# A change to a kernel

A Trainium2 kernel in raw Bass. Each change is traced through the code before it is run; then its result is given, and at the end why.

## The inputs

From the reference program:

~~~python
D_MODEL = 1024
BATCH = 1
SEQ = 512
DEPTH = 1
HEAD_DIM = 64
NA_HEADS = 8
NA_WIDTH = NA_HEADS * HEAD_DIM
NA_ROWS = 8
NA_COLS = 16
GRID_W = 64
DIL_PAIRS = ((128, 1), (512, 4), (2048, 16))
NB_GROUPS = len(DIL_PAIRS)
NB_HEADS_PER_GROUP = 4
NB_HEADS = NB_GROUPS * NB_HEADS_PER_GROUP
NB_WIDTH = NB_HEADS * HEAD_DIM
ALIBI_MAX_EXP = 8.0
LOCAL_QBLOCK = 64
D_FF = 2816
N_IN = 3 * NA_WIDTH + 3 * NB_WIDTH + 2 * D_MODEL
NORM_EPS = 1e-6
ATTN_SCALE = HEAD_DIM ** -0.5
DEPTH_2 = 2
CHUNK = 64
Q_BLOCK = 128
N_MIXERS = 4
GW = D_MODEL // N_MIXERS
HG = GW // HEAD_DIM
CG = GW // HG
DQ = HEAD_DIM // 2
RW_DECAY_RANK = 32
RW_A_RANK = 32
RW_GATE_RANK = 64
RW_GN_EPS = 64e-5
SG_CHUNK = 128
FFN_CONV = 3
ROPE_THETA = 10000.0
EPS = 1e-6
NEG_INF = -1e30
A_SIZES = [GW, GW, GW, RW_DECAY_RANK, RW_A_RANK, RW_GATE_RANK]
B_SIZES = [GW, GW, GW]
C_SIZES = [GW, GW]
D_SIZES = [GW, GW, GW, HG]
GROUP_COLS = [sum(A_SIZES), sum(B_SIZES), sum(C_SIZES), sum(D_SIZES)]
def setup_inputs(seed=0):
    out = dict(first_inputs(seed))
    for name, value in second_inputs(seed + 1).items():
        if name != "x":
            out[name + "_2"] = value
    return out
def setup_inputs(seed=0):
    import zlib
    import numpy as np
    out = dict(_drawn_inputs(seed))
    spreads = {}
    factors = {'ffn2_post_g': 3.532,
     'ada_b_2': 2.67,
     'norm1_g_2': 4.674,
     'norm2_g_2': 4.237,
     'rw_w0_2': 4.168,
     'rw_w_up_2': 4.879,
     'rw_a0_2': 8.0,
     'rw_k_k_2': 200.0,
     'rw_k_a_2': 8.0,
     'rw_ln_g_2': 64.0,
     'rw_ln_b_2': 200.0,
     'df_lam_q1_2': 43.882,
     'df_lam_k1_2': 42.815,
     'df_lam_q2_2': 8.0,
     'df_lam_k2_2': 64.0,
     'df_q_g_2': 8.0,
     'df_k_g_2': 8.0,
     'df_sub_g_2': 200.0,
     'sg_b_2': 23.163,
     'sg_ln_g_2': 35.69,
     'sg_ln_b_2': 64.0,
     'fx_q_g_2': 67.842,
     'fx_k_g_2': 65.933,
     'fx_f_b_2': 34.454,
     'ffn_conv_b_2': 22.806}
    for name, (base, spread) in spreads.items():
        noise = np.random.default_rng([zlib.crc32(name.encode()), seed]).standard_normal(out[name].shape)
        drawn = base * np.exp(spread * noise) if base else spread * noise
        out[name] = jnp.asarray(drawn.astype(out[name].dtype))
    for name, factor in factors.items():
        out[name] = (out[name] * factor).astype(out[name].dtype)
    return out
~~~

## The kernel

This version passes the check below. Parts that the changes do not touch are left out, as marked.

~~~python
from contextlib import ExitStack, contextmanager
import numpy as np
import concourse.bass as bass
from concourse import mybir
F32 = mybir.dt.float32
F32R = mybir.dt.float32r
ALU = mybir.AluOpType
ACT = mybir.ActivationFunctionType
AX = mybir.AxisListType
P = 128
T = 512
NT = T // P
D = 1024
KD = D // P
# ... lines 15 to 25 left out
class Counts:
# ... lines 27 to 40 left out
    def mark(self, sem, name):
        self.value[sem] = self.value.get(sem, PRIME) + 1
        self.names[self.scope + name] = (sem, self.value[sem])
        if self.stream:
            self.names[self.scope + self.of(self.stream, self.now, name)] = (sem, self.value[sem])
        return self.sems[sem], 1
    def done(self, name, back=0):
        if not self.known or back > self.now:
            return self.sems["pe"], PRIME
        full = self.scope + name
        if self.stream:
            turn = self.scope + self.of(self.stream, self.now - back, name)
            full = turn if turn in self.known else full
        sem, value = self.known[full if full in self.known else name]
        return self.sems[sem], value
    def mine(self, sem):
        return self.sems[sem], self.value.get(sem, PRIME)
# ... lines 58 to 60 left out
def by_time(x, n):
    return x[:, n * P:n * P + P]
# ... lines 63 to 81 left out
class Machine:
    def __init__(self, nc, ctx, m):
# ... lines 84 to 88 left out
        sem = lambda n: ctx.enter_context(nc.semaphore(n))
# ... lines 90 to 93 left out
        self.const_landed, self.mats_landed = sem("columns_landed"), sem("matrices_landed")
# ... lines 95 to 98 left out
        self.bank = [ctx.enter_context(nc.psum_tensor(f"bank{b}", [P, 512], F32)) for b in range(8)]
# ... lines 100 to 108 left out
        self.sq = self.alias("h_squares", [P, KD, T], F32, self.places["h_hi"])
# ... lines 110 to 143 left out
        for i in range(first, s.passes if after is None else after):
            self.m.turn(s.name, i)
            for j in range(s.body):
                one(i, j)
        self.m.turn("", 0)
    def act_hi(self, act, s, i, j, layer=0):
        slot = (s.first + j) % RAW
        act.wait_ge(self.landed[slot], s.turn(i, j, layer) * 16 + 16)
        act.wait_ge(self.chunk_done, s.number(i, j, layer) + (PRIME + 1 - HI))
        act.activation(self.whi[slot][:, :], self.raw[slot][:, :], ACT.Copy).then_inc(self.hi_made, 1)
    def pool_stream(self, pool, s, layer=0, part=None, head=0):
        def one(i, j):
            kt = s.chunks[j][3]
            slot, lo = (s.first + j) % RAW, (s.first + j) % LO
            pool.wait_ge(self.hi_made, s.number(i, j, layer) + (PRIME + 1))
            pool.wait_ge(self.chunk_done, s.number(i, j, layer) + (PRIME + 1 - LO))
            pool.tensor_tensor(self.wlo[lo][:, 0:kt * P], self.raw[slot][:, 0:kt * P],
                               self.whi[slot][:, 0:kt * P].bitcast(F32), ALU.subtract).then_inc(self.lo_made, 1)
        if part is not None:
            for j in part:
                one(0, j)
        else:
            for j in range(head, s.body):
                one(0, j)
            self.run(pool, s, one, 1)
    def chunk_ready(self, eng, s, i, j, layer=0):
        eng.wait_ge(self.chunk_done, s.number(i, j, layer) + (PRIME + 1))
    def pe_tile(self, pe, s, j, k, bank, hi, lo, first, last):
        wh, wl = self.whi[(s.first + j) % RAW], self.wlo[(s.first + j) % LO]
        b = slice(k * P, k * P + P)
        pe.matmul(bank[:, :], wh[:, b], hi[:, k, :], start=first, stop=False)
        pe.matmul(bank[:, :], wh[:, b], lo[:, k, :], start=False, stop=False)
        return pe.matmul(bank[:, :], wl[:, b], hi[:, k, :], start=False, stop=last)
    def pe_part(self, pe, s, j, bank, hi, lo, part, parts):
        at = [KD * n // parts for n in (part, part + 1)]
        if part == 0:
            pe.wait_ge(self.lo_made, s.number(0, j, 0) + (PRIME + 1))
        for k in range(*at):
            ins = self.pe_tile(pe, s, j, k, bank, hi, lo, k == 0, k == KD - 1)
        if part == parts - 1:
            ins.then_inc(self.chunk_done, 1)
    def pe_chunk(self, pe, s, i, j, bank, hi, lo, layer=0, first=True, last=True, tiles=None, order=None, amid=None):
        order = range(s.chunks[j][3]) if order is None else order
        pe.wait_ge(self.lo_made, s.number(i, j, layer) + (PRIME + 1))
        for n, k in enumerate(order):
            if amid is not None and n == len(order) // 2:
                amid()
            if tiles is not None:
                for name in [tiles(k)] if isinstance(tiles(k), str) else tiles(k):
                    pe.wait_ge(*self.m.done(name))
            ins = self.pe_tile(pe, s, j, k, bank, hi, lo, first and n == 0, last and n == len(order) - 1)
        ins.then_inc(self.chunk_done, 1)
    def pe_two(self, pe, s, banks, hi, lo, layer, tiles, lag=3):
        for k in range(KD + lag):
            if k < KD:
                if k == 0:
                    pe.wait_ge(self.lo_made, s.number(0, 0, layer) + (PRIME + 1))
                pe.wait_ge(*self.m.done(tiles(k)))
                ins = self.pe_tile(pe, s, 0, k, banks[0], hi, lo, k == 0, k == KD - 1)
                if k == KD - 1:
                    ins.then_inc(self.chunk_done, 1)
            if k >= lag:
                if k == lag:
                    pe.wait_ge(self.lo_made, s.number(0, 1, layer) + (PRIME + 1))
                ins = self.pe_tile(pe, s, 1, k - lag, banks[1], hi, lo, k == lag, k == KD + lag - 1)
        ins.then_inc(self.chunk_done, 1)
    def rms_act(self, act, nm, src, ready, sq=None, landed=None):
        m, sq = self.m, self.sq if sq is None else sq
        for k in range(KD):
            if ready is not None:
                act.wait_ge(*m.done(ready(k)))
            if landed is not None and k % 2 == 0:
                act.wait_ge(landed[k // 2], 16)
            if k == 0:
                act.activation(self.tmp[2][:, 0:1], self.eps, ACT.Sqrt).then_inc(*m.mark("act", f"{nm}.table"))
            act.activation(sq[:, k, :], src[:, k, :], ACT.Square).then_inc(*m.mark("act", f"{nm}.sq{k}"))
        act.wait_ge(*m.done(f"{nm}.sum{KD - 1}"))
        act.activation(self.tmp[2][:, 0:P], self.bank[7][:, 0:P], ACT.Sqrt, bias=self.eps, scale=1.0 / D).then_inc(*m.mark("act", f"{nm}.std"))
    def rms_pe(self, pe, nm, sq=None):
        m, sq = self.m, self.sq if sq is None else sq
# ... lines 224 to 232 stand in the diff
        if k == 0:
            pe.wait_ge(self.mats_landed, 16)
        for t in range(NT):
            x = pe.matmul(self.bank[7][32 * t:32 * t + 32, 0:P], self.ones[:, 0:32], by_time(sq[:, k, :], t),
                          start=k == 0, stop=k == KD - 1)
        x.then_inc(*m.mark("pe", f"{nm}.sum{k}"))
    def spread_pe(self, pe, nm):
        m = self.m
        pe.wait_ge(*m.done(f"{nm}.rows"))
        for t in range(NT):
            row = self.ident[:, 32 * t:32 * t + 1].to_broadcast([P, P])
            x = pe.matmul(by_time(self.bank[6], t), row, self.tmp[3][:, 0:P], start=True, stop=True)
        x.then_inc(*m.mark("pe", f"{nm}.rstd"))
    def rms_dve(self, dve, nm):
        m = self.m
        dve.wait_ge(*m.done(f"{nm}.std"))
        dve.reciprocal(self.tmp[3][:, 0:P], self.tmp[2][:, 0:P]).then_inc(*m.mark("dve", f"{nm}.rows"))
        dve.wait_ge(*m.done(f"{nm}.rstd"))
    def post_dve(self, dve, nm, gain, half, h=None, h_gain=None):
        m = self.m
        self.rms_dve(dve, nm)
        for k in range(KD + 1):
            if k < KD:
                t = self.tmp[4 + k % 4]
                dve.scalar_tensor_tensor(t[:, :], self.f[:, k, :], gain(k), self.bank[6][:, :], ALU.mult, ALU.mult).then_inc(*m.mark("dve", f"{nm}.t{k}"))
                dve.wait_ge(*m.done(f"{nm}.t{k}"))
                dve.scalar_tensor_tensor(self.x[:, k, :], t[:, :], half, self.x[:, k, :], ALU.mult, ALU.add).then_inc(*m.mark("dve", f"{nm}.x{k}"))
            if h is not None and k:
                self.bare_lo(dve, h, h_gain, k - 1)
        dve.wait_ge(*m.mine("dve"))
    def halve_dve(self, dve, nm, columns):
        dve.tensor_scalar(columns, columns, 0.5, None, ALU.mult).then_inc(*self.m.mark("dve", f"{nm}.halved"))
        dve.wait_ge(*self.m.done(f"{nm}.halved"))
    def shared_post_dve(self, dve, nm, gain, h=None, h_gain=None):
        m = self.m
        self.rms_dve(dve, nm)
        for k in range(KD + 2):
            if k < KD:
                t = self.tmp[4 + k % 4]
                if k >= 4 and k % 2:
                    dve.wait_ge(*m.done(f"{nm}.x{k - 4}"))
                dve.scalar_tensor_tensor(t[:, :], self.f[:, k, :], gain(k), self.bank[6][:, :], ALU.mult, ALU.mult).then_inc(*m.mark("dve", f"{nm}.t{k}"))
                if k % 2 == 0:
                    dve.wait_ge(*m.done(f"{nm}.t{k}"))
                    dve.tensor_tensor(self.x[:, k, :], t[:, :], self.x[:, k, :], ALU.add).then_inc(*m.mark("dve", f"{nm}.x{k}"))
            if h is not None and k >= 2:
                dve.wait_ge(*m.done(f"{nm}.x{k - 2}"))
                self.bare_lo(dve, h, h_gain, k - 2)
        dve.wait_ge(*m.mine("dve"))
        dve.wait_ge(*m.done(f"{nm}.x{KD - 1}"))
    def shared_post_pool(self, pool, nm):
        m = self.m
        for k in range(1, KD, 2):
            pool.wait_ge(*m.done(f"{nm}.t{k}"))
            pool.tensor_tensor(self.x[:, k, :], self.tmp[4 + k % 4][:, :], self.x[:, k, :], ALU.add).then_inc(*m.mark("pool", f"{nm}.x{k}"))
    def bare_lo(self, dve, nm, gain, k):
        dve.wait_ge(*self.m.done(f"{nm}.hh{k}"))
        dve.scalar_tensor_tensor(self.hl[:, k, :], self.x[:, k, :], gain(k), self.hh[:, k, :].bitcast(F32), ALU.mult, ALU.subtract).then_inc(*self.m.mark("dve", f"{nm}.h{k}"))
    def bare_act(self, act, nm, ready, gain, following, landed=None, weights=None):
        m = self.m
        for k in range(KD):
            if ready is not None:
                act.wait_ge(*m.done(ready(k)))
            if weights is not None and k == 0:
                self.act_hi(act, weights, 0, 0)
            if landed is not None and k % 2 == 0:
                act.wait_ge(landed[k // 2], 16)
            act.activation(self.hh[:, k, :], self.x[:, k, :], ACT.Copy, scale=gain(k)).then_inc(*m.mark("act", f"{nm}.hh{k}"))
            if weights is not None and k == 2:
                self.act_hi(act, weights, 0, 1)
        self.act_hi(act, following, 0, 2)
        self.first_squares_act(act, nm)
    def first_squares_act(self, act, nm):
        for k in range(KD):
            act.activation(self.first_squares[:, k, :], self.x[:, k, :], ACT.Square).then_inc(*self.m.mark("act", f"{nm}.sq{k}"))
    def turned_act(self, act, nm, ready, gain, following, source, target):
        m = self.m
        for k in range(KD):
            act.wait_ge(*m.done(ready(k)))
            act.activation(target(self.hh[:, k, :]), source(self.x[:, k, :]), ACT.Copy, scale=gain(k)).then_inc(*m.mark("act", f"{nm}.hh{k}"))
# ... lines 313 to 320 left out
    def bare_std_act(self, act, nm):
        m = self.m
        act.wait_ge(*m.done(f"{nm}.sum{KD - 1}"))
        act.activation(self.tmp[2][:, 0:P], self.bank[7][:, 0:P], ACT.Sqrt, bias=self.eps, scale=1.0 / D).then_inc(*m.mark("act", f"{nm}.std"))
    def bare_factor_dve(self, dve, nm, factor=None, source=lambda x: x, target=lambda x: x):
# ... lines 326 to 329 left out
    def token_factor_pe(self, pe, nm, factor):
        m = self.m
        pe.wait_ge(*m.done(f"{nm}.factor"))
        for c, order in enumerate((by_time, by_class)):
# ... lines 334 to 341 left out
    def pre_dve(self, dve, nm, gain, source=lambda x: x, target=lambda x: x):
# ... lines 343 to 352 left out
    def pre_act(self, act, nm, source=lambda x: x, target=lambda x: x):
# ... lines 354 to 377 left out
        self.pair, self.keys, self.at, self.wide, self.bank, self.bank_at = pair, keys, at, wide, bank, bank_at
# ... lines 379 to 382 left out
class PairAttention:
    def __init__(self, mc, nm, units, q, k, v, z, pt, turned, o_banks, evac, q_ready, v_ready, hi, lo, staged, table):
        self.mc, self.nm, self.units = mc, nm, units
# ... lines 386 to 395 left out
        mc, m, nm, units = self.mc, self.mc.m, self.nm, self.units
# ... lines 397 to 411 left out
        mc, m, nm, units = self.mc, self.mc.m, self.nm, self.units
# ... lines 413 to 457 left out
    def turn_out(self, eng, mine, n):
        mc, m, nm = self.mc, self.mc.m, self.nm
        for name, by, bank, dst, src, pars in self.evac:
            if by != mine:
# ... lines 462 to 467 left out
            if mine == "act":
# ... lines 469 to 472 left out
        mc, m, nm = self.mc, self.mc.m, self.nm
# ... lines 474 to 481 left out
        mc, m, nm = self.mc, self.mc.m, self.nm
# ... lines 483 to 498 left out
    def rows_dve(self, dve, n):
        mc, m, nm = self.mc, self.mc.m, self.nm
# ... lines 501 to 503 left out
        for par in range(2):
# ... lines 505 to 507 left out
            for k, (first, last, table, scale) in enumerate(u.sums):
# ... lines 509 to 513 left out
                dve.tensor_tensor_reduce(self.z[n % 3][:, par, p.at:p.at + w],
                                         mc.bank[p.bank[par]][:, p.bank_at:p.bank_at + w], table(par), scale[par], 3e38,
                                         ALU.add, ALU.min, low[:, c:c + 1]).then_inc(
                                             *m.mark("dve", f"{nm}.z{n}.{par}"))
            if len(u.sums) == 2:
                dve.wait_ge(*m.mine("dve"))
# ... lines 520 to 522 left out
        mc, m, nm = self.mc, self.mc.m, self.nm
# ... lines 524 to 531 left out
    def dve(self, dve, begun):
# ... lines 533 to 540 left out
        dve.wait_ge(*m.mine("dve"))
    def pool(self, pool):
        mc, m, nm = self.mc, self.mc.m, self.nm
# ... lines 544 to 556 left out
    def done(self):
        return [f"{self.nm}.lo{self.count - 1}", f"{self.nm}.hi{self.count - 1}"]
class Project:
    def __init__(self, mc, stream, hi, lo, ready, put, order=lambda j, x: x, scale=lambda j: 1.0, blocks=False, tiles=None, factor=None, norm=None, begun=0):
        self.tiles, self.factor, self.norm, self.begun = tiles, factor, norm, begun
        self.mc, self.s, self.hi, self.lo, self.ready, self.put = mc, stream, hi, lo, ready, put
# ... lines 563 to 588 left out
    def empty(self, eng, mine, layer):
        s, mc, m = self.s, self.mc, self.mc.m
        def one(i, j):
            if mine == "act":
                mc.act_hi(eng, s, i, j + AHEAD, layer)
            dst, by = self.put(i, j)
            if by != mine:
# ... lines 596 to 606 left out
            elif mine == "act":
# ... lines 608 to 617 left out
    def done(self):
        return [f"{self.s.name}.out{j}" for j in range(self.s.body)]
class ProjectTokens:
    def __init__(self, mc, stream, hi, lo, ready, v, groups, second=(), factor=None, between={}):
        self.factor, self.between = factor, between
        self.mc, self.s, self.hi, self.lo, self.ready, self.v, self.groups = mc, stream, hi, lo, ready, v, groups
        self.second = second
    def pe(self, pe, layer=0):
        s, mc, m = self.s, self.mc, self.mc.m
# ... lines 627 to 647 left out
    def empty(self, eng, mine, layer):
        s, mc, m = self.s, self.mc, self.mc.m
        for b0, j0, j1, wide, at, order in self.groups:
            for j in range(j0, j1):
                if mine == "act":
# ... lines 653 to 658 left out
            for n in range(NT):
# ... lines 660 to 664 left out
                if mine == "act" and n % 2 == 0:
                    eng.activation(dst, src, ACT.Copy, scale=factor).then_inc(*m.mark("act", f"{s.name}.out{b0 + n}"))
                elif mine == "dve" and n % 2:
# ... lines 668 to 672 left out
    def done(self):
        return [f"{self.s.name}.out{g[0] + n}" for g in self.groups for n in range(NT)]
class LayerProject(Project):
# ... lines 676 to 689 left out
        s, mc, m, b = self.s, self.mc, self.mc.m, self.block
# ... lines 691 to 699 left out
    def dve(self, dve, layer):
        s, mc, m, b = self.s, self.mc, self.mc.m, self.block
        for j in range(s.body):
            if j < 7:
                dve.wait_ge(*m.done(f"{s.name}.now{j}"))
                dve.scalar_tensor_tensor(b.pj[:, j, 1:T], mc.bank[j % 4][:, 0:T - 1], b.col("mu", j), b.pj[:, j, 1:T], ALU.mult, ALU.add).then_inc(*m.mark("dve", f"{s.name}.out{j}"))
# ... lines 706 to 709 left out
class LayerTokens:
    def __init__(self, mc, stream, ready, block):
        self.mc, self.s, self.ready, self.block = mc, stream, ready, block
    def pe(self, pe, layer):
        s, mc, m = self.s, self.mc, self.mc.m
        mc.need(pe, *self.ready)
        def product(out, j, n, i, per, wide, k):
            wh, wl = mc.whi[(s.first + j) % RAW], mc.wlo[(s.first + j) % LO]
            b = slice(i * wide, i * wide + wide)
            hi, lo = by_time(mc.hh[:, k, :], n), by_time(mc.hl[:, k, :], n)
# ... lines 720 to 739 left out
        s, mc, m, v = self.s, self.mc, self.mc.m, self.block.v3
# ... lines 741 to 752 left out
    def dve(self, dve, layer):
        s, mc, m, v = self.s, self.mc, self.mc.m, self.block.v3
# ... lines 755 to 764 left out
        dve.wait_ge(*m.mine("dve"))
# ... lines 766 to 769 left out
    def done(self):
        return [f"{self.s.name}.out{n}" for n in range(6)]
class Modulation:
    def __init__(self, mc, nm, first, ready, ada):
        self.mc, self.nm, self.first, self.ready, self.ada = mc, nm, first, ready, ada
        self.begun = False
    def sp(self, sp, i):
        mc, m = self.mc, self.mc.m
# ... lines 778 to 783 left out
    def dve(self, dve, i, j):
        mc, m = self.mc, self.mc.m
# ... lines 786 to 789 left out
        if j == 3:
            dve.wait_ge(*m.mine("dve"))
            dve.tensor_copy(mc.mod_all[:, i * 4 + self.first:i * 4 + self.first + 4], mc.ada_sum[:, :]).then_inc(
                *m.mark("dve", f"{self.nm}.put"))
            dve.wait_ge(*m.mine("dve"))
class FeedForward:
    def __init__(self, mc, nm, first, ready, ada=(None, None), norm=None):
        self.mc, self.nm, self.ready, self.norm = mc, nm, ready, norm
# ... lines 798 to 805 left out
        self.mc.sp_stream(sp, self.up, arrays, after=lambda i: self.ada_up.sp(sp, i) if i else None, each=begin)
# ... lines 807 to 812 left out
        self.mc.sp_stream(sp, self.down, arrays, after=rows, late=late)
# ... lines 814 to 817 left out
        mc, m, nm = self.mc, self.mc.m, self.nm
# ... lines 819 to 843 left out
        mc, m, nm = self.mc, self.mc.m, self.nm
# ... lines 845 to 863 left out
    def dve(self, dve):
        mc, m, nm = self.mc, self.mc.m, self.nm
# ... lines 866 to 894 left out
        dve.wait_ge(*m.mine("dve"))
class ConvFeedForward(FeedForward):
# ... lines 897 to 907 left out
        mc, m, nm = self.mc, self.mc.m, self.nm
# ... lines 909 to 928 left out
        mc, m, nm = self.mc, self.mc.m, self.nm
# ... lines 930 to 946 left out
    def dve(self, dve, layer):
        mc, m, nm = self.mc, self.mc.m, self.nm
        def up(i, j):
# ... lines 950 to 952 left out
            for back in (1, 2):
                dve.scalar_tensor_tensor(t[:, back:T], mc.bank[j][:, 0:T - back], self.column(f"tap{2 - back}", i * 4 + j), t[:, back:T], ALU.mult, ALU.add).then_inc(*m.mark("dve", f"{nm}.tap{2 - back}{j}"))
                dve.wait_ge(*m.mine("dve"))
# ... lines 956 to 962 left out
        def down(i, j):
            o, part = divmod(j, 3)
            if part == 2:
                mc.chunk_ready(dve, self.down, i, j, layer)
                xs = mc.x[:, i * 4 + o, :]
                dve.scalar_tensor_tensor(xs, mc.bank[o][:, :], self.gate(i * 4 + o), xs, ALU.mult, ALU.add).then_inc(*m.mark("dve", f"{nm}.f{o}"))
        mc.run(dve, self.down, down)
        dve.wait_ge(*m.mine("dve"))
# ... lines 971 to 975 left out
for _n, _w in LAYER_COLUMNS:
    LAYER_AT[_n] = sum(w for _, w in LAYER_COLUMNS[:len(LAYER_AT)])
LAYER_WIDTH = sum(w for _, w in LAYER_COLUMNS)
# ... lines 979 to 999 left out
class SecondBlock:
    def __init__(self, mc, ins, first, n_layer=2):
        self.mc, self.m, self.ins, self.n_layer = mc, mc.m, ins, n_layer
# ... lines 1003 to 1039 left out
        width = sum(w for _, w in SHARED)
# ... lines 1041 to 1067 left out
        m, mc, ins = self.m, self.mc, self.ins
# ... lines 1069 to 1075 left out
        m, mc, ins = self.m, self.mc, self.ins
# ... lines 1077 to 1096 left out
        m, mc = self.m, self.mc
# ... lines 1098 to 1105 left out
    def dve_all(self, dve):
        m, mc, col, pj = self.m, self.mc, self.col, self.pj
        tt, ts, stt = dve.tensor_tensor, dve.tensor_scalar, dve.scalar_tensor_tensor
        MU, AD, SU = ALU.mult, ALU.add, ALU.subtract
        for l in range(self.n_layer):
          with m.layer(l):
            dve.wait_ge(mc.layer_landed, l * 32 + 32)
            tt(self.mod[:, :], mc.mod_all[:, l * 48:l * 48 + 48], self.lc[:, LAYER_AT["ada_b"]:LAYER_AT["ada_b"] + 48], AD).then_inc(*m.mark("dve", "vector"))
            dve.wait_ge(*m.mine("dve"))
            for b in range(2):
# ... lines 1116 to 1118 left out
                dve.wait_ge(*m.mine("dve"))
                tt(self.gain[:, 8 * b:8 * b + 8], self.gain[:, 8 * b:8 * b + 8], self.lc[:, n:n + 8], MU).then_inc(*m.mark("dve", "vector"))
                dve.wait_ge(*m.mine("dve"))
            mc.shifted_dve(dve, "l1")
            dve.wait_ge(*m.mine("dve"))
# ... lines 1124 to 1126 left out
            dve.wait_ge(*m.mine("dve"))
            la = LAYER_AT["lam"]
            for c in range(2):
                tt(self.lc[:, la + 64 * c:la + 64 * c + 32], self.lc[:, la + 64 * c:la + 64 * c + 32], self.lc[:, la + 64 * c + 32:la + 64 * c + 64], MU).then_inc(*m.mark("dve", "vector"))
                dve.wait_ge(*m.mine("dve"))
                dve.tensor_reduce(self.lamc[:, c:c + 1], self.lc[:, la + 64 * c:la + 64 * c + 32], AX.X, AD).then_inc(*m.mark("dve", "df.dots"))
                dve.wait_ge(*m.mine("dve"))
# ... lines 1134 to 1142 left out
            dve.wait_ge(*m.mine("dve"))
# ... lines 1144 to 1153 left out
        self.N, self.NT, self.TM = hat("mat_N", two, 0), hat("mat_NT", two, 2), hat("mat_TM", two, 10)
# ... lines 1155 to 1165 left out
    def rw_prep_dve(self, dve, j, l):
        m, mc, col = self.m, self.mc, self.col
        tt, ts, stt = dve.tensor_tensor, dve.tensor_scalar, dve.scalar_tensor_tensor
        MU, AD, SU = ALU.mult, ALU.add, ALU.subtract
        own = lambda: dve.wait_ge(*m.mine("dve"))
# ... lines 1171 to 1241 left out
    def rw_prep_act(self, act, j):
        m, mc, col, pj = self.m, self.mc, self.col, self.pj
        both = range(2)
        if 8 <= j <= 15:
            act.wait_ge(*m.done(f"l.pa.out{j - 1}"))
            act.activation(self.squares[:, j - 8, :], self.pt_(j - 1), ACT.Square).then_inc(*m.mark("act", f"dfp.sq{j - 8}"))
# ... lines 1248 to 1265 left out
        elif j == 13:
            act.wait_ge(*m.done("dfp.sum"))
# ... lines 1268 to 1281 left out
        elif j == 17:
# ... lines 1283 to 1285 left out
            act.wait_ge(*m.mine("act"))
            act.activation(F, F, ACT.Exp, scale=-1.0).then_inc(*m.mark("act", "fx.exp"))
            act.wait_ge(*m.mine("act"))
            act.activation(F, F, ACT.Ln, bias=1.0).then_inc(*m.mark("act", "fx.ln"))
    def rw_prep_pe(self, pe, j, l):
        m, mc, pj, lo = self.m, self.mc, self.pj, self.lora
# ... lines 1292 to 1306 left out
        elif j == 12:
# ... lines 1308 to 1311 left out
            x.then_inc(*m.mark("pe", "dfp.sum"))
# ... lines 1313 to 1321 left out
    def v_prep_pe(self, pe, j):
        m, mc, pj, lo = self.m, self.mc, self.pj, self.lora
        mm = lambda out, a, b: pe.matmul(out, a, b, start=True, stop=True)
        if j == 0:
# ... lines 1326 to 1331 left out
            x.then_inc(*m.mark("pe", "fxp.sum"))
# ... lines 1333 to 1342 left out
    def v_prep_act(self, act, j):
        m, mc, pj = self.m, self.mc, self.pj
        if j == 0:
# ... lines 1346 to 1348 left out
            mc.need(act, "fxp.sum")
# ... lines 1350 to 1356 left out
    def v_prep_dve(self, dve, j):
        m, mc, col = self.m, self.mc, self.col
        tt, ts, stt = dve.tensor_tensor, dve.tensor_scalar, dve.scalar_tensor_tensor
        MU, AD, SU = ALU.mult, ALU.add, ALU.subtract
        own = lambda: dve.wait_ge(*m.mine("dve"))
# ... lines 1362 to 1423 left out
    def rw_pe(self, pe):
        m, mc = self.m, self.mc
# ... lines 1426 to 1428 left out
        bank = self.scan_bank
# ... lines 1430 to 1510 left out
        def variances():
            for i, k in enumerate((2, 3, 0, 1)):
                heads = self.sh["head_window"][:, 6 - 2 * i:38 - 2 * i]
                for q in range(NT):
                    x = mm(bank("var")[32 * q:32 * q + 32, 0:P], heads, by_time(mc.tmp[k], q), start=i == 0, stop=i == 3)
            x.then_inc(*m.mark("pe", "mx.var"))
        def spread(i):
            for q in range(NT):
                for par in range(2):
                    row = mc.ident[:, 32 * q + 2 * i + par:32 * q + 2 * i + par + 1].to_broadcast([P, HD])
                    x = mm(by_time(bank(f"x{i}")[halves[par], :], q), row, mc.tmp[6][:, 0:P])
# ... lines 1522 to 1532 left out
        need("l.pc.out3", "fxp.n2")
# ... lines 1534 to 1536 left out
        need("fxp.n3", "rw.N0.0")
# ... lines 1538 to 1720 left out
        need("fxp.n0", "fxp.n1", "fxp.n2", "fxp.n3", "mx.z7.0")
# ... lines 1722 to 1804 left out
        m, mc, pj, U = self.m, self.mc, self.pj, self.units
# ... lines 1806 to 2110 left out
    def rw_pool(self, pool):
        m, mc, pj, U = self.m, self.mc, self.pj, self.units
# ... lines 2113 to 2121 left out
        def gating(n):
            pool.tensor_tensor(v[:, n, :], v[:, n, :], self.sgrow[:, 0, :], ALU.mult).then_inc(*m.mark("pool", "sg.g"))
            pool.wait_ge(*m.mine("pool"))
            pool.tensor_tensor(v[:, n, :], v[:, n, :], self.sgrow[:, 1, :], ALU.add).then_inc(*m.mark("pool", "sg.v"))
# ... lines 2126 to 2135 left out
        pool.tensor_tensor(self.pick[0:8, :, :], one(0), one(4), ALU.add).then_inc(*m.mark("pool", "fx.pick"))
        pool.tensor_tensor(self.sgw[:, :, :], self.sgw[:, :, :], tri, ALU.mult).then_inc(*m.mark("pool", "sg.w"))
        need("rw.N1.0")
        pool.tensor_tensor(cut(self.TM, 1), cut(self.N, 1), mask("eye2"), ALU.add).then_inc(*m.mark("pool", "rw.IN1"))
        gating(3)
        need("rw.N0.0")
        pool.tensor_tensor(cut(self.TM, 0), cut(self.N, 0), mask("eye2"), ALU.add).then_inc(*m.mark("pool", "rw.IN0"))
# ... lines 2143 to 2221 left out
    def rw_dve(self, dve, l):
        m, mc, col, pj, U = self.m, self.mc, self.col, self.pj, self.units
        tt, ts, stt = dve.tensor_tensor, dve.tensor_scalar, dve.scalar_tensor_tensor
        MU, AD, SU = ALU.mult, ALU.add, ALU.subtract
        need = lambda *names: mc.need(dve, *names)
        own = lambda: dve.wait_ge(*m.mine("dve"))
# ... lines 2228 to 2568 left out
        m, mc, col, pj = self.m, self.mc, self.col, self.pj
# ... lines 2570 to 2586 left out
        m, mc, pj = self.m, self.mc, self.pj
# ... lines 2588 to 2606 left out
def build(nc, ins, out, known):
    m = Counts(known)
    with ExitStack() as ctx:
        mc = Machine(nc, ctx, m)
        ncol = ins["columns"].shape[1]
        mc.cols = mc.sbuf("columns", [P, ncol])
        nmat = ins["matrices"].shape[1]
        mc.mats = mc.sbuf("matrices", [P, nmat])
        mc.ident, mc.ones = mc.mats[:, 0:P], mc.mats[:, P:2 * P]
        mc.eps = mc.cols[:, ncol - 1:ncol]
        mc.negmax, mc.sums, mc.inv = (mc.sbuf(n, [P, 32]) for n in ("negmax", "sums", "inv"))
        mc.lows = mc.sbuf("lows", [P, 16])
        mc.mod_all = mc.sbuf("mod_all", [P, 96])
        mc.silu_c, mc.ada_sum = mc.sbuf("silu_c", [P, D]), mc.sbuf("ada_sum", [P, 4])
        mc.token_factor = mc.sbuf("token_factor", [P, 4 * NT])
        mc.layer_landed, mc.late_landed = (
            ctx.enter_context(nc.semaphore(n)) for n in ("layer_landed", "late_landed"))
        mc.ada_landed = [ctx.enter_context(nc.semaphore(f"ada_landed{k}")) for k in range(2)]
        mc.ada = [mc.alias(f"ada{k}", [P, D], F32, mc.places[f"tmp{4 + 2 * k}"]) for k in range(2)]
# ... lines 2626 to 2631 left out
        mc.ah = at("hidden_hi", [P, KF, T], F32R, 0)
        mc.first_squares = at("first_squares", [P, KD, T], F32, 30)
        mc.factor = second.F if second is not None else mc.sbuf("factor", [P, T])
        mc.al = at("hidden_lo", [P, KF, T], F32R, KF)
# ... lines 2636 to 2650 left out
        ada = [Modulation(mc, n, f, ready, ins["ada"]) for n, f, ready in (
            ("ada1.", -4, "n1.h7"), ("ada2.", up - 4, "ada1.3"), ("ada3.", up, "ada2.3"),
            ("ada4.", up + 4, "n3.h7"), ("ada5.", 2 * up + 4, "ada4.3"))]
        ff1 = FeedForward(mc, "ff1", 0, "n1.h", (ada[0], (ada[1], ada[2])), "n1")
# ... lines 2655 to 2660 left out
        ff2 = FeedForward(mc, "ff2", w_out.end, "n3.h", (ada[3], (ada[4],)), "n3")
# ... lines 2662 to 2664 left out
        pa_kq = Project(mc, a_kq, mc.hh, mc.hl, [],
                        lambda i, j: ((qa if j // 4 else ka)[:, j % 4, :], "dve"),
                        scale=lambda j: HD ** -0.5 if j // 4 else 1.0, tiles=lambda k: f"n2.h{k}", factor=mix_factor, norm="n2")
        pa_v = ProjectTokens(mc, a_v, mc.hh, mc.hl, ["n2.token_factor"] * NT, va, [(4, 0, 4, 512, 0, by_time)], factor="n2",
# ... lines 2669 to 2679 left out
        def near_out(n, bank):
            p, t = divmod(n, NT)
            return by_time(oah[:, p, :], t), bank[:, 0:P]
        a_att = PairAttention(mc, "aatt", near, qa, ka, va, z_a, pt_a, lambda par, i: (4 + par, i * P), [6, 7],
                              [("pt0.", "act", 4, lambda w: pt_a[:, 0, 0:w], lambda b, w: b[:, 0:w], (0,)),
                               ("pt1.", "dve", 5, lambda w: pt_a[:, 1, 0:w], lambda b, w: b[:, 0:w], (1,))],
                              pa_kq.done(), (pa_v.done()[:2], pa_v.done()[2:]), near_out, lambda n: by_time(oal[:, n // NT, :], n % NT),
# ... lines 2687 to 2694 left out
        pb_v = ProjectTokens(mc, b_v, mc.hh, mc.hl, pb_kq.done()[8:], vb,
                             [(0, 0, 4, 512, 0, by_class), (4, 4, 6, 256, 512, by_time)], factor="n2",
# ... lines 2697 to 2742 left out
        def dve_second(dve):
            if second is None:
                return
            dve.wait_ge(*m.mine("dve"))
            second.dve_all(dve)
        def sp_first(sp, x_part):
            def begin(j):
                if j == 0:
                    x_part(0)
                    x_part(1)
                if j == 1:
                    x_part(2)
                    sp.dma_start(mc.mats[:, :], ins["matrices"]).then_inc(mc.mats_landed, 16)
                    x_part(3)
                if j == 2:
                    sp.dma_start(mc.silu_c[:, :], ins["c"]).then_inc(mc.c_landed, 16)
            ff1.sp(sp, ins, begin)
            mc.sp_stream(sp, a_kq, ins)
            sp.wait_ge(*m.done("ff1.alo1"))
            sp.wait_ge(mc.chunk_done, PRIME + ff1.end)
            mc.sp_stream(sp, a_v, ins, each=lambda j: sp.dma_start(
                table_a[:, 2 * j:2 * j + 2, :], ins["table_a"][:, 2 * j:2 * j + 2, :]).then_inc(mc.table_landed[0], 16))
            def dilated_tables(j):
                if j == 3:
                    for x in a_att.done():
                        sp.wait_ge(*m.done(x))
                    sp.dma_start(table_b[:, :, :], ins["table_b"]).then_inc(mc.table_landed[1], 16)
                    sp.dma_start(table_c[:, :, :], ins["table_c"]).then_inc(mc.table_landed[1], 16)
            mc.sp_stream(sp, b_kq, ins, each=dilated_tables)
            mc.sp_stream(sp, b_v, ins)
            mc.sp_stream(sp, gates, ins)
            mc.sp_stream(sp, w_out, ins)
            if second is not None:
                second.sp_columns(sp, 0)
            ff2.sp(sp, ins)
        def pool_first(pool):
            ff1.pool(pool)
            mc.pool_stream(pool, a_kq, part=range(AHEAD))
            mc.turned_pool(pool, "n2")
            mc.pool_stream(pool, a_kq, head=AHEAD)
            mc.pool_stream(pool, a_v)
            mc.pool_stream(pool, b_kq, part=range(2))
            a_att.pool(pool)
            mc.pool_stream(pool, b_kq, head=2)
            mc.pool_stream(pool, b_v)
            mc.pool_stream(pool, gates, part=range(2))
            b_att.pool(pool)
            mc.pool_stream(pool, gates, head=2)
            mc.pool_stream(pool, w_out)
            mc.pool_stream(pool, ff2.up, part=range(AHEAD))
            mc.shared_post_pool(pool, "p2")
            mc.pool_stream(pool, ff2.up, head=AHEAD)
            mc.pool_stream(pool, ff2.down)
            mc.pool_stream(pool, second.s_a, 0, range(AHEAD))
            mc.shared_post_pool(pool, "p4")
        def act_first(act):
            mc.bare_act(act, "n1", None, lambda k: col("ffn1_pre_g", k), ff1.up, mc.x_landed, ff1.up)
            def activate_c():
                act.wait_ge(mc.c_landed, 16)
                act.activation(mc.silu_c[:, :], mc.silu_c[:, :], ACT.Silu).then_inc(*m.mark("act", "ada.c"))
            ff1.act(act, activate_c)
            mc.rms_act(act, "p1", mc.f, lambda k: m.of("ff1.down", k // 4, f"ff1.f{k % 4}"))
            mc.turned_act(act, "n2", lambda k: f"p1.x{k}", lambda k: col("mix_pre_g", k), a_kq, grid_order, block_order)
            mc.act_hi(act, a_kq, 0, 3)
            mc.bare_std_act(act, "n2")
            for j in range(2, a_kq.body):
                mc.act_hi(act, a_kq, 0, j + AHEAD)
            pa_v.act(act)
            a_att.act(act, 3)
            pb_kq.act(act)
            pb_v.act(act)
            b_att.act(act, 2)
            def gate(i, j):
                mc.act_hi(act, gates, i, j + AHEAD)
                if j < 2:
                    act.wait_ge(*m.done(f"gate.f{j}"))
                    act.activation(mc.tmp[j][:, :], mc.tmp[j][:, :], ACT.Sigmoid).then_inc(*m.mark("act", f"gate.s{j}"))
                if j == 3:
                    act.wait_ge(*m.done("gate.sum"))
                    act.activation(mh[:, i, :], mc.tmp[4][:, :], ACT.Copy).then_inc(*m.mark("act", "gate.hi"))
            mc.run(act, gates, gate)
            pw_out.act(act)
            mc.rms_act(act, "p2", mc.f, lambda k: f"wo.out{k}")
            mc.bare_act(act, "n3", lambda k: f"p2.x{k}", lambda k: col("ffn2_pre_g", k), ff2.up)
            ff2.act(act)
            mc.rms_act(act, "p4", mc.f, lambda k: m.of("ff2.down", k // 4, f"ff2.f{k % 4}"))
# ... lines 2829 to 2836 stand in the diff
            a_att.dve(dve, 3)
            pb_kq.dve(dve)
            pb_v.dve(dve)
            b_att.dve(dve, 2)
            def gate(i, j):
                if j < 2:
                    mc.chunk_ready(dve, gates, i, j)
                    dve.tensor_tensor(mc.tmp[j][:, :], mc.bank[j][:, :], mix_factor[:, :], ALU.mult).then_inc(*m.mark("dve", f"gate.f{j}"))
                if j >= 2:
                    mc.chunk_ready(dve, gates, i, j)
                    dve.wait_ge(*m.done(f"gate.s{j - 2}"))
                    dve.wait_ge(*m.done("gate.lo", back=1))
                    dve.tensor_tensor(mc.tmp[j][:, :], mc.tmp[j - 2][:, :], mc.bank[j][:, :], ALU.mult).then_inc(*m.mark("dve", f"gate.m{j - 2}"))
                if j == 3:
                    dve.wait_ge(*m.mine("dve"))
                    dve.tensor_tensor(mc.tmp[4][:, :], mc.tmp[2][:, :], mc.tmp[3][:, :], ALU.add).then_inc(*m.mark("dve", "gate.sum"))
                    dve.wait_ge(*m.done("gate.hi"))
                    dve.tensor_tensor(ml[:, i, :], mc.tmp[4][:, :], mh[:, i, :].bitcast(F32), ALU.subtract).then_inc(*m.mark("dve", "gate.lo"))
# ... lines 2855 to 2860 stand in the diff
        def pe_first(pe):
            ff1.pe(pe)
            mc.rms_pe(pe, "p1")
            pa_kq.pe(pe)
            pa_v.pe(pe)
            a_att.pe(pe, 4, lambda pe, part: mc.pe_part(pe, b_kq, 0, mc.bank[0], mc.hh, mc.hl, part, 3))
            pb_kq.pe(pe)
            pb_v.pe(pe)
            b_att.pe(pe, 3, lambda pe, part: mc.pe_part(pe, gates, 0, mc.bank[0], mc.hh, mc.hl, part, 3))
            def gate(i, j):
                if i == j == 0:
                    return
                if j == 3:
                    for x in b_att.done():
                        pe.wait_ge(*m.done(x))
                pe.wait_ge(*m.done(f"gate.f{j}" if j < 2 else f"gate.m{j - 2}", back=1))
                hi, lo = ((mc.hh, mc.hl), (mc.hh, mc.hl), (oah, oal), (obh, obl))[j]
                mc.pe_chunk(pe, gates, i, j, mc.bank[j], hi, lo)
            mc.run(pe, gates, gate)
            def product(i, j):
                if j == 0:
                    pe.wait_ge(*m.done(m.of(gates.name, gates.passes - 2, "gate.lo")))
                if j >= 4:
                    pe.wait_ge(*m.done(f"wo.out{j - 4}"))
                mc.pe_chunk(pe, w_out, i, j, mc.bank[j % 4], mh, ml, tiles=None if j else lambda k: ["gate.lo"] if k == KD - 1 else [])
            mc.run(pe, w_out, product)
            mc.rms_pe(pe, "p2")
            ff2.pe(pe)
            mc.rms_pe(pe, "p4")
        block = ctx.enter_context(nc.Block())
        @block.sync
        def _(sp):
            xt = ins["x"].rearrange("(k p) t -> p k t", p=P)
            sp.dma_start(mc.cols[:, :], ins["columns"]).then_inc(mc.const_landed, 16)
            def x_part(q):
                sp.dma_start(mc.x[:, 2 * q:2 * q + 2, :], xt[:, 2 * q:2 * q + 2, :]).then_inc(mc.x_landed[q], 16)
            if 1 in PARTS:
                sp_first(sp, x_part)
            sp_second(sp)
            for k in range(KD):
                sp.wait_ge(*m.done("L1." + m.of("l.ff.down", k // 4, f"l.ff.f{k % 4}") if second else f"p4.x{k}"))
                sp.dma_start(out[k * P:k * P + P, :], mc.x[:, k, :]).then_inc(mc.stored, 16)
            sp.wait_ge(mc.stored, 16 * KD)
        @block.gpsimd
        def _(pool):
            pool.sem_inc(mc.sems["pool"], PRIME)
            pool.sem_inc(mc.lo_made, PRIME)
            if 1 in PARTS:
                pool_first(pool)
            pool_second(pool)
        @block.scalar
        def _(act):
            act.sem_inc(mc.sems["act"], PRIME)
            act.sem_inc(mc.hi_made, PRIME)
            act.wait_ge(mc.const_landed, 16)
            if 1 in PARTS:
                act_first(act)
            act_second(act)
        @block.vector
        def _(dve):
            dve.sem_inc(mc.sems["dve"], PRIME)
            dve.wait_ge(mc.const_landed, 16)
            if 1 in PARTS:
                dve_first(dve)
            dve_second(dve)
        @block.tensor
        def _(pe):
            pe.sem_inc(mc.sems["pe"], PRIME)
            pe.sem_inc(mc.chunk_done, PRIME)
            if 1 in PARTS:
                pe_first(pe)
            pe_second(pe)
    return m
def toeplitz_index():
    return np.arange(BT)[None, :] - np.arange(P)[:, None] - (NT - 1) * P
def table_near(rpb):
    p, c = np.arange(P)[:, None], np.arange(BT)[None, :]
    row = (c // 64) - (p // 64) - 6
    cq, ck = p % 64, c % 64
    col0 = np.clip(cq - 8, 0, 48)
# ... lines 2941 to 3051 left out
def layout(a):
# ... lines 3053 to 3090 left out
    d["matrices"] = np.concatenate([np.eye(P, dtype=np.float32), np.ones((P, P), np.float32), h[0], h[1],
# ... lines 3092 to 3108 left out
~~~

## The check

Each version is built for the chip and then run in the instruction-level simulator with its race detector on. The run must end, and the outputs must be finite and agree with the reference within bounds. A version can fail by a data race, a semaphore race, a deadlock, NaN or inf, wrong values, a read of memory that it has not written, or a refusal by the build. The simulator fills memory that was never written with NaN and refuses most reads of bytes that still belong to an earlier tile.

## Change 1, to the kernel above

~~~diff
--- before.py
+++ after.py
@@ -224,9 +224,21 @@
         for k in range(KD):
             self.square_sum_pe(pe, nm, sq, k)
         self.spread_pe(pe, nm)
+    def first_sums_dve(self, dve, nm):
+        m, total = self.m, self.first_squares[:, 0, :]
+        dve.wait_ge(*m.done(f"{nm}.sq0"))
+        for k in range(1, KD):
+            dve.wait_ge(*m.done(f"{nm}.sq{k}"))
+            dve.tensor_tensor(total, total, self.first_squares[:, k, :], ALU.add).then_inc(*m.mark("dve", f"{nm}.total"))
+            dve.wait_ge(*m.mine("dve"))
     def first_sums_pe(self, pe, nm):
-        for k in range(KD):
-            self.square_sum_pe(pe, nm, self.first_squares, k)
+        m = self.m
+        pe.wait_ge(*m.done(f"{nm}.total"))
+        pe.wait_ge(self.mats_landed, 16)
+        for t in range(NT):
+            x = pe.matmul(self.bank[7][32 * t:32 * t + 32, 0:P], self.ones[:, 0:32], by_time(self.first_squares[:, 0, :], t),
+                          start=True, stop=True)
+        x.then_inc(*m.mark("pe", f"{nm}.sum{KD - 1}"))
     def square_sum_pe(self, pe, nm, sq, k):
         m = self.m
         pe.wait_ge(*m.done(f"{nm}.sq{k}"))
@@ -2829,8 +2841,10 @@
         def dve_first(dve):
             for k in range(KD):
                 mc.bare_lo(dve, "n1", lambda k: col("ffn1_pre_g", k), k)
+            mc.first_sums_dve(dve, "n1")
             ff1.dve(dve)
             mc.post_dve(dve, "p1", lambda k: col("ffn1_post_g", k), 0.5)
+            mc.first_sums_dve(dve, "n2")
             mc.bare_factor_dve(dve, "n2", mix_factor, grid_order, block_order)
             pa_kq.dve(dve)
             pa_v.dve(dve)
@@ -2855,6 +2869,7 @@
             mc.run(dve, gates, gate)
             pw_out.dve(dve)
             mc.shared_post_dve(dve, "p2", lambda k: col("mix_post_g", k), "n3", lambda k: col("ffn2_pre_g", k))
+            mc.first_sums_dve(dve, "n3")
             ff2.dve(dve)
             mc.halve_dve(dve, "p4", mc.cols[:, ins["where"]["ffn2_post_g"]:ins["where"]["ffn2_post_g"] + KD])
             mc.shared_post_dve(dve, "p4", lambda k: col("ffn2_post_g", k))
~~~

### Trace

1. The diff, in order.
   - New `first_sums_dve` adds `first_squares[:, 1..7, :]` into `first_squares[:, 0, :]` in place. It marks `{nm}.total` on the `dve` semaphore seven times.
   - `first_sums_pe` drops eight calls of `square_sum_pe`. It waits for `{nm}.total` and `mats_landed`, then issues four matmuls into bank 7 and marks only `{nm}.sum7`.
   - `dve_first` gains the call for "n1" between `bare_lo` and `ff1.dve`.
   - It gains "n2" between `post_dve` and `bare_factor_dve`.
   - In the tail it gains "n3" between `shared_post_dve` "p2" and `ff2.dve`.

2. Which value does `done("n1.total")` give, given seven marks of one name? `mark` executes `self.names[self.scope + name] = (sem, self.value[sem])`, so each mark overwrites the last. After k = 1..7 the name holds the value of k = 7. If the earlier `dve` marks put k = 1 at v, then PE waits for v+6. `dve` is incremented by DVE alone, one per mark, so v+6 cannot be met by an earlier add or another engine's increment. The names n1, n2 and n3 are distinct. If PE makes the call while a stream is set, `done` tries the turn name and falls back to `full`, which DVE recorded outside any stream because `run` ends with `self.m.turn("", 0)`. The wait means the complete sum.

3. Are the in-place adds ordered on DVE? The Trainium skill's page on VectorE warns that the drain does not make a same-engine read-after-write safe without a semaphore. Here k = 1 writes `total` and increments; then `dve.wait_ge(*m.mine("dve"))` waits for that same value. k = 2 reads `total` only afterwards, and k = 7 likewise. Before each add, `done(f"{nm}.sq{k}")` covers ACT's write of slice k, and `sq0` covers slice 0. Both inputs and the output are [128, 512] F32 in SBUF starting at partition 0, legal for VectorE, with the output exactly over input 0. The race question on DVE closes on the `mine` wait.

4. What does PE read and write? Rows `32*t:32*t+32` of bank 7, columns 0:128, for t = 0, 1, 2, 3. The stationary operand is `ones[:, 0:32]`, contraction 128, moving `by_time(first_squares[:, 0, :], t)`. With `start=True, stop=True`, each matmul clears the bits of one 32-partition quadrant of the bank; the Trainium skill's PSUM page gives bank by quadrant as the zero region, so t = 1 does not disturb t = 0. The result per quadrant is the sum over 128 rows of the sum over eight slices, the same 1024 squares as before in another order of fp32 addition. `scale=1.0 / D` in `bare_std_act` still fits. Values hold.

5. Which waits left with the removed block? Eight waits on `sq{k}` and the `mats_landed` wait at k = 0. The latter is restated. The former are reached through DVE: ACT increments sq k, DVE waits for it, DVE increments total, PE waits. Only slice 0 is now read by PE; slices 1 to 7 are read by DVE alone.

6. Does bank 7 keep an order with its earlier reader? For n2 the earlier reader is ACT's `p1.std`. DVE waits for `p1.std` in `rms_dve`, then makes `p1.x`, then `n2.total`; PE writes after that. For n3, `p2.std` precedes `p2.rows` on DVE, and `n3.total` is later still. For n2, ACT's `n1.std` precedes `p1` in ACT's order and PE's p1 sums come between. No unordered pair appears on the printed lines.

7. Can DVE's new place at n1 starve something? DVE now waits for `n1.sq7` before `ff1.dve`. ACT in `bare_act` makes hh0..hh7, calls `act_hi` for chunk 2, then makes the squares. That `act_hi` needs `chunk_done` at PRIME + 3 - HI. If HI is 3 nothing is needed; if 2, chunk 0 must end. Chunk 0 needs the h tiles, which `bare_lo` made before the new call, and wlo from Pool, which needs hi_made of chunk 0, issued at k = 0. None of it needs `ff1.dve`. PE's own lines in `ff1.pe` are left out; the sums there had to precede the factor that the DVE evacuation uses.

8. Is there a cycle at n2? On its printed lines ACT's `turned_act` waits only for `p1.x{k}`, all issued by `post_dve` before the new call. The rest of that function, with the squares, is left out. DVE's next line, `bare_factor_dve`, already depended on sum 7 through std, so DVE already stood behind the same eight squares before `pa_kq.dve`. Any work that PE must finish ahead of `first_sums_pe` could not have depended on `pa_kq.dve` before either. No new cycle.

9. At n3, `shared_post_dve` issues `bare_lo` for k = 0..7 and waits for the Pool's `p2.x7`. ACT's `bare_act` waits for `p2.x{k}`, does hh, then `act_hi` for chunk 2, then squares. DVE waits for them with all of n3.h already produced, so PE can run chunks 0 and 1. The chain ends.

10. Does the longer use of `first_squares` meet another tenant? `at(..., 30)` lies in `hidden_lo`, which starts at KF = 2816/128 = 22, so tiles 30..37 are lo 8..15. For n1 and n3 DVE's accesses come before its own `ff1.dve` or `ff2.dve`, and hidden values need the factor, which follows PE's sum. For n2, ACT's next round of squares waits for `p2.x`, far behind on DVE. Attention buffers written by DVE follow in program order with its waits. The placements of `table_a` and of `qa`, `ka`, `va` are left out; the DMA of `table_a` waits for `ff1.alo1` and `ff1.end`, and no printed line shows it over tiles 30..37.

11. Are lost names needed? `sum0` to `sum6` of n1, n2, n3 no longer exist; the printed consumer, `bare_std_act`, asks for `sum{KD - 1}` only. `rms_pe` still calls `square_sum_pe` for p1, p2, p4 and keeps all eight. Whether the second block calls `first_sums_pe` is in left-out lines; nothing printed shows it.

12. Weighing: no fault is established. The riskiest new access is DVE's in-place write of slice 0 against PE's read of it, closed by `pe.wait_ge(*m.done(f"{nm}.total"))` resolving to the seventh increment. The residue is unseen callers and the neighbours of the aliased region. The forecast is a pass.

Verdict before the run: it passes the check (chance of passing: 85 in 100).

### Result

The version passed the check. It also gave the right result on a Trainium2 chip.

## Why change 1 passed

A near version deadlocked:

~~~text
DeadlockException: Deadlock detected!
simulate(): machine quiescent with 6 timeline(s) still parked — deadlock:
  Core 0: DVE waits for an instruction of its own.
  Core 0: DVE is stuck at I-6317 (EventSemaphore, just before kernel.py:232): dve_done (Sem102) is 73 and must be >= 79. DVE I-6318 (TensorTensor, kernel.py:232) would add 1, but comes 1 instruction after this wait, on the same engine; 1534 more instructions would add to it.
  Core 0: ACT is stuck at I-2854 (Activation, kernel.py:336): pe_done (Sem100) is 64 and must be >= 65. PE I-9730 (Matmult, kernel.py:239) would add 1, but comes 4 instructions after I-9726, where PE is stuck; 567 more instructions would add to it.
[cut]
~~~

From that version to this one:

~~~diff
--- before.py
+++ after.py
@@ -231,5 +231,5 @@
             dve.wait_ge(*m.done(f"{nm}.sq{k}"))
             dve.tensor_tensor(total, total, self.first_squares[:, k, :], ALU.add).then_inc(*m.mark("dve", f"{nm}.total"))
-            dve.wait_ge(*m.done(f"{nm}.total"))
+            dve.wait_ge(*m.mine("dve"))
     def first_sums_pe(self, pe, nm):
         m = self.m
~~~

The delicate place is the accumulation chain in `first_sums_dve`. One name, `{nm}.total`, is marked seven times, and `mark` overwrites `self.names[self.scope + name]`, so `done` yields only the value after the last add. That suits PE, which needs the finished sum. It does not suit DVE between adds, where `dve.wait_ge(*m.mine("dve"))` uses the current count `self.value` instead. The rule comes from the code; a skill page adds that the per-op DRAIN does not make a DVE read-after-write safe, so a wait or an explicit drain must stand there.

The near version wrote `dve.wait_ge(*m.done(f"{nm}.total"))` at that place. Its message fits exactly. `dve_done` was 73 and the wait asked for 79: six further adds, k = 2 to 7, separate the first mark from the seventh. I-6318, a TensorTensor of the same loop, stands one instruction after the wait I-6317 on the same in-order queue. DVE therefore waits for its own later work. PE, stuck at I-9726, likely at its wait for `total`, never issues I-9730, and ACT lacks `pe_done` 65. With `mine`, the first wait would ask for 73, already due from the add just issued.

The trace in hindsight. The forecast was right. Steps 2 and 3 decided it: seven marks, the name ending at v+6, and DVE waiting on its current count. The message's 73 and 79 agree with v and v+6. Steps 7, 8, 10 and 11 rested partly on left-out lines: `HI`, `ff1.pe`, the rest of `turned_act`, the table placements and any callers in the second block. The pass settles for the simulator that these hide no failure; the chip's right result is separate evidence for that run. The trace did not state that `done` in the inner loop would deadlock, though step 2 gave the numbers.

To carry over. When a loop marks one name repeatedly, check whether each wait wants the last mark or the latest one issued. A wait inside the loop on the name's final value stops the engine that must still produce it.
